# A change to a kernel

A Trainium2 kernel in raw Bass. Each change is traced through the code before it is run; then its result is given, and at the end why.

## The inputs

From the reference program:

~~~python
D_MODEL = 1024
BATCH = 1
SEQ = 256
DEPTH = 2
HEAD_DIM = 64
ROT_DIM = HEAD_DIM // 4
ROPE_THETA = 500000.0
NORM_EPS = 1e-6
Q_BLOCK = 128
D_FF = 2816
NEG_INF = -1e30
A_GROUPS = 4
A_CHUNK = 128
A_WIDTH = A_GROUPS * HEAD_DIM
B_HEADS = 12
B_KV_HEADS = 3
B_WIDTH = B_HEADS * HEAD_DIM
B_KV_WIDTH = B_KV_HEADS * HEAD_DIM
CMP_LEN = 32
CMP_STRIDE = 16
CMP_HIDDEN = 256
SLC_BLOCK = 64
SLC_TOPN = 8
WINDOW = 512
N_BRANCH = 3
FORCE_SCORE = 1e4
C_HEADS = 8
C_WIDTH = C_HEADS * HEAD_DIM
IDX_HEADS = 4
IDX_DIM = 32
IDX_ROT = IDX_DIM // 4
DSA_TOPK = 256
D_HEADS = 8
D_WIDTH = D_HEADS * HEAD_DIM
MOBA_BLOCK = 256
MOBA_TOPK = 3
EVEN_SPLITS = (2 * A_WIDTH, B_WIDTH) + (B_KV_WIDTH,) * 6 + (B_HEADS * N_BRANCH,)
ODD_SPLITS = (C_WIDTH, HEAD_DIM, HEAD_DIM, IDX_HEADS * IDX_DIM, IDX_DIM, IDX_HEADS, D_WIDTH, D_WIDTH, D_WIDTH)
EVEN_IN = sum(EVEN_SPLITS)
ODD_IN = sum(ODD_SPLITS)
MIX_OUT = A_WIDTH + B_WIDTH
N_EVEN = (DEPTH + 1) // 2
N_ODD = DEPTH // 2
RWKV_HEADS = 8
def setup_inputs(seed=0):
    out = dict(first_inputs(seed))
    for name, value in second_inputs(seed + 1).items():
        if name != "x":
            out[name + "_2"] = value
    return out
def setup_inputs(seed=0):
    import zlib
    import numpy as np
    out = dict(_drawn_inputs(seed))
    spreads = {}
    factors = {'rwkv_ln_g_2': 4.416,
     'rwkv_ln_b_2': 2.934,
     'vres_b_2': 81.53,
     'mla_q_norm_g_2': 8.0,
     'mla_kv_norm_g_2': 5.687,
     'mla_qk_norm_q_2': 8.0,
     'mla_qk_norm_k_2': 8.0,
     'gdn_norm_g_2': 3.225,
     'vres_mu_2': 8.0,
     'vres_down_2': 4.417,
     'vres_up_2': 4.374,
     'ple_norm_g_2': 2.668}
    for name, (base, spread) in spreads.items():
        noise = np.random.default_rng([zlib.crc32(name.encode()), seed]).standard_normal(out[name].shape)
        drawn = base * np.exp(spread * noise) if base else spread * noise
        out[name] = jnp.asarray(drawn.astype(out[name].dtype))
    for name, factor in factors.items():
        out[name] = (out[name] * factor).astype(out[name].dtype)
    return out
~~~

## The kernel

This version passes the check below. Parts that the changes do not touch are left out, as marked.

~~~python
from collections import namedtuple
from contextlib import ExitStack
import numpy as np
import concourse.bass as bass
from concourse import mybir
F32 = mybir.dt.float32
BF16 = mybir.dt.bfloat16
I32 = mybir.dt.int32
U32 = mybir.dt.uint32
ALU = mybir.AluOpType
ACT = mybir.ActivationFunctionType
AX = mybir.AxisListType.X
P = 128
S = 256
# ... lines 15 to 28 left out
def constant_table():
# ... lines 30 to 32 left out
    parts["ident"] = (row == col)
# ... lines 34 to 45 left out
    parts["ident_halves"] = halves(parts["ident"])
# ... lines 47 to 168 left out
def lay_out(inp):
# ... lines 170 to 173 left out
    a["consts"] = constant_table()[0]
# ... lines 175 to 211 left out
class Program:
    def __init__(self, nc, inp, tables):
        self.nc, self.inp = nc, inp
# ... lines 215 to 217 left out
        self.before = None
        sb = lambda name, n: self.ctx.enter_context(nc.sbuf_tensor(name, [P, n], F32))
        self.ring = sb("ring", RING)
        self.x_sb = sb("x_resid", TB * D)
        self.xT_sb = sb("xT_norm", KT * S)
        self.consts = sb("constants", inp["consts"].shape[1])
# ... lines 224 to 236 left out
        self.x = self.x_sb[:].rearrange("p (b d) -> p b d", b=TB)
        self.xT = self.xT_sb[:].rearrange("p (k t) -> p k t", k=KT)
        self.loads, self.queue = {}, nc.scalar
# ... lines 240 to 242 left out
        self.ident = self.const("ident")
    def const(self, name):
        at, n = self.const_at[name]
        return self.consts[:, at:at + n]
# ... lines 247 to 249 left out
    def load(self, name, dst, src, queue=None):
        if name not in self.loads:
            self.loads[name] = self.ctx.enter_context(self.nc.semaphore(f"loaded_{name}")), 0
        loaded, count = self.loads[name]
        (queue or self.queue).dma_start(dst, src).then_inc(loaded, 16)
        self.loads[name] = loaded, count + 16
    def load_row(self, dst, name, queue=None, group=None):
        at, n = self.row_at[name]
        self.load(group or name, dst, self.inp["rows"][0:1, at:at + n].to_broadcast([P, n]), queue)
    def wait_load(self, eng, *names):
        for name in names:
            eng.wait_ge(*self.loads[name])
    def phase(self):
        return Phase(self)
    def solo(self, engine, steps, loads=()):
# ... lines 265 to 272 left out
        self.prog = prog
# ... lines 274 to 292 left out
        self.prog.before = self
# ... lines 294 to 302 left out
    def __init__(self, prog, at=0):
        self.prog, self.at = prog, at
# ... lines 305 to 318 left out
        self.prog, self.pieces = prog, pieces
# ... lines 320 to 336 left out
def chunk_weights(prog, flat, widths, places, kt=KT):
# ... lines 338 to 356 left out
def transposes(prog, sources, dst, width=P, gains=None):
    n = len(sources)
    banks = [(b, min(4, n - 4 * b)) for b in range(-(-n // 4))]
    with prog.phase() as ph:
        bank_full, emptied = ph.semaphore("bank_full"), [ph.semaphore("emptied_by_scalar"), ph.semaphore("emptied_by_vector")]
        @ph.block.tensor
        def _(pe):
            for b, m in banks:
                if b >= 8:
                    pe.wait_ge(emptied[b % 2], (b - 8) // 2 + 1)
                for j in range(m):
                    last = pe.transpose(prog.psum[0:width, b % 8, j * P:(j + 1) * P], sources[4 * b + j],
                                        prog.ident)
# ... lines 370 to 389 left out
class Head:
    def __init__(self, prog, ph, xn, gain, scaled=True, rows=None, rstd=None):
        self.prog, self.xn, self.gain, self.scaled = prog, xn, gain, scaled
# ... lines 393 to 395 left out
    def on_tensor(self, pe):
        prog = self.prog
        src = self.xn if self.scaled else prog.x
        for j in range(4):
            for b in range(TB):
                if self.scaled:
                    pe.wait_ge(self.piece_scaled, TB * j + b + 1)
                for i in range(2):
                    k = 2 * j + i
                    last = pe.transpose(prog.psum[:, 4 + j, i * S + b * P:i * S + (b + 1) * P],
                                        src[:, b, k * P:(k + 1) * P], prog.ident)
# ... lines 407 to 411 left out
        prog = self.prog
# ... lines 413 to 426 left out
        prog = self.prog
# ... lines 428 to 433 left out
class Tail:
    def __init__(self, prog, ph, junk, order=None):
        self.prog, self.junk = prog, junk
# ... lines 437 to 439 left out
    def on_scalar(self, act):
        prog = self.prog
        act.activation(prog.warm, prog.ident[:, 0:1], ACT.Sqrt)
# ... lines 443 to 451 left out
        prog = self.prog
# ... lines 453 to 457 left out
class TwoNorms:
    def __init__(self, prog, ph, junk, order, gain, rows):
        self.prog, self.junk, self.order, self.gain, self.rows = prog, junk, order, gain, rows
# ... lines 461 to 463 left out
    def on_scalar(self, act):
        prog = self.prog
        act.activation(prog.warm, prog.ident[:, 0:1], ACT.Sqrt)
# ... lines 467 to 485 left out
        prog = self.prog
# ... lines 487 to 498 left out
def turn_block(prog, pe, block, bank):
    b, n = block
    for k in range(4):
        last = pe.transpose(prog.psum[:, bank, k * P:(k + 1) * P], prog.x[:, b, n * BANK + k * P:n * BANK + (k + 1) * P], prog.ident)
# ... lines 503 to 507 left out
class Exit:
    def __init__(self, prog, ph, junk, gain, banks, norm=True):
        self.prog, self.junk, self.gain, self.banks, self.norm = prog, junk, gain, banks, norm
# ... lines 511 to 515 left out
    def on_scalar(self, act):
        prog = self.prog
        if self.norm:
            act.activation(prog.warm, prog.ident[:, 0:1], ACT.Sqrt)
# ... lines 520 to 529 left out
    def __init__(self, prog, ph, junk, gain, banks, blocks=LAST_ROWS, norm=True):
        self.prog, self.junk, self.gain, self.banks, self.blocks, self.norm = prog, junk, gain, banks, blocks, norm
# ... lines 532 to 556 left out
        prog = self.prog
# ... lines 558 to 575 left out
def feed_forward(prog, weights, gain, factor=1.0, after=(), side=None, loads=None, meanwhile=None, fresh=False, exit_gain=None, then="rows", last_norm=None):
# ... lines 577 to 614 left out
    with prog.phase() as ph:
# ... lines 616 to 652 left out
        def _(pe):
            def gate_up(c, name):
                left, right = factors[name]
                a, w = x_of[left], gate_up_weights(c)[right]
                if name == "P1":
                    if c == 0:
                        weights.wait(pe, 0)
                    else:
                        weights.wait(pe, c + 1)
                    if c == 1:
                        pe.wait_ge(first_posted, 1)
                        pe.wait_ge(posted, posted_at(0, "u2"))
                    elif c:
                        pe.wait_ge(silu_ready, 2 * c - 1)
                if name == "P5" and c:
                    pe.wait_ge(posted, posted_at(c - 1, "up0"))
                if name == "P2" and c:
                    pe.wait_ge(p1_copied, c + 1)
                    pe.wait_ge(posted, posted_at(c, "u2"))
                if name == "P3":
                    if c == 0:
                        weights.wait(pe, 1)
                    pe.wait_ge(posted, posted_at(c, "up1"))
                if name in SUM_OF:
                    pe.wait_ge(summed, 4 * c + SUM_OF[name])
                if name in MIX_OF and c == 0:
                    pe.wait_ge(x_mixed_done, MIX_OF[name])
                bank = 5 if c == 0 and name == "P2" else UP_BANK[name]
                fresh = name != "P3" and not (name == "P2" and c)
                for k in range(KT // 2):
                    if c == 0 and k == 0 and name in ("P1", "P2"):
                        entry.wait_block(pe, FIRST_ROWS[name == "P2"])
                    last = pe.matmul(psum[:, bank, 0:GROUP], a[:, k, :], w[:, k, :], start=(fresh and k == 0),
                                     stop=(k == KT // 2 - 1), skip_group_check=True)
                last.then_inc(made, 1)
            def down(g, name):
                left, right = factors[name]
                if g == 0:
                    if name == "P1":
                        pe.wait_ge(silu_ready, 2 * total - 1)
                    elif name == "P4":
                        pe.wait_ge(posted, posted_at(total - 1, "gate1"))
                    elif name == "P3":
                        pe.wait_ge(posted, posted_at(total - 1, "up0"))
                if name == "P1":
                    weights.wait(pe, weights.down + g)
                    pe.wait_ge(copied, g + 1)
                if name in SUM_OF:
                    pe.wait_ge(down_summed, 4 * g + SUM_OF[name])
                if name in MIX_OF:
                    pe.wait_ge(mixed, 4 * g + MIX_OF[name])
                return pe.matmul(psum[:, DOWN_BANK[name], :], hidden_of(g)[left], down_weights(g)[right],
                                 start=(g == 0), stop=(g == total - 1), skip_group_check=True)
            prog.wait_load(pe, "ident")
            if fresh:
                prog.wait_load(pe, "x")
            entry.on_tensor(pe)
            for c in range(total):
                for name in order_of(c):
                    gate_up(c, name)
            for g in range(total - 2):
                for name in PRODUCTS:
                    last = down(g, name)
                last.then_inc(pair_used, 1)
                if side and 1 <= g <= 4:
                    side.half_on_tensor(pe, g - 1, TURN_BANK)
            for name in LAST_PRODUCTS:
                down(total - 2, name)
                down(total - 1, name).then_inc(acc_made, 1)
                if not last_norm:
                    if name == "P5":
                        tail.on_tensor(pe, 0)
                    elif name == "P7":
                        pe.wait_ge(p1_copied, total + 1)
                        tail.on_tensor(pe, 1)
        @ph.block.scalar
        def _(act):
            def place_blocks(c):
                act.wait_ge(turned, c + 1)
                of = up_blocks.rearrange("p i (f n) -> p (i f) n", f=2)
                for m in range(4):
                    for j in range(4):
                        last = act.activation(hT[strip(m), c, 0:4, strip(j)], of[strip(j), :, strip(m)], ACT.Copy)
# ... lines 736 to 742 stand in the diff
                act.wait_ge(made, made_at(c, "P1"))
                act.activation(p1, psum[:, UP_BANK["P1"], 0:GROUP], ACT.Copy).then_inc(p1_copied, 1)
                if c:
                    place_blocks(c - 1)
                    act.wait_ge(made, made_at(c, "P2"))
                    act.activation(silu[:, 0, :], psum[:, UP_BANK["P2"], 0:GROUP], ACT.Silu, scale=prog.rstd[:, 0:1]).then_inc(silu_ready, 1)
                else:
                    act.wait_ge(first_posted, 1)
                    act.wait_ge(entry.ready, 1)
                    act.activation(silu[:, 0, :], first_gate, ACT.Silu, scale=prog.rstd[:, 0:1]).then_inc(silu_ready, 1)
                act.wait_ge(posted, posted_at(c, "gate1"))
                act.activation(silu[:, 1, :], gate1, ACT.Silu, scale=prog.rstd[:, 1:2]).then_inc(silu_ready, 1)
            place_blocks(total - 1)
            if meanwhile:
                meanwhile.on_scalar(act)
            if side:
                for i in range(4):
                    side.half_on_scalar(act, i, TURN_BANK)
                side.root(act)
            act.wait_ge(acc_made, 1)
            act.activation(p1_wide, psum[:, DOWN_BANK["P1"], :], ACT.Copy).then_inc(p1_copied, 1)
            tail.on_scalar(act)
        @ph.block.gpsimd
        def _(pool):
            if side:
                side.scale_on_pool(pool)
        @ph.block.vector
        def _(dve):
            bank = lambda name: psum[:, UP_BANK[name], 0:GROUP]
            def mix_x(i):
                out, a, b, op = (("S1", "21", "22", ALU.add), ("S2", "S1", "11", ALU.subtract),
                                 ("S3", "11", "21", ALU.subtract), ("S4", "12", "S2", ALU.subtract))[i]
                if i in (1, 3):
                    dve.wait_ge(x_mixed_done, i)
                dve.tensor_tensor(x_of[out], x_of[a], x_of[b], op).then_inc(x_mixed_done, 1)
            def sum_up(c, i):
                w = gate_up_weights(c)
                out, a, b = (("T1", "12", "11"), ("T2", "22", "T1"), ("T3", "22", "12"), ("T4", "T2", "21"))[i]
                if i == 0:
                    if c == 0:
                        weights.wait(dve, 0)
                        weights.wait(dve, 1)
                    else:
                        weights.wait(dve, c + 1)
                elif i in (1, 3):
                    dve.wait_ge(summed, 4 * c + i)
                dve.tensor_tensor(w[out], w[a], w[b], ALU.subtract).then_inc(summed, 1)
            def sum_down(g, i):
                w = down_weights(g)
                out, a, b = (("T1", "12", "11"), ("T2", "22", "T1"), ("T3", "22", "12"), ("T4", "T2", "21"))[i]
                if i == 0:
                    weights.wait(dve, weights.down + g)
                    if g >= 2:
                        dve.wait_ge(pair_used, g - 1)
                elif i in (1, 3):
                    dve.wait_ge(down_summed, 4 * g + i)
                dve.tensor_tensor(w[out], w[a], w[b], ALU.subtract).then_inc(down_summed, 1)
            def sums_behind(c, i):
                if c < total - 1:
                    sum_up(c + 1, i)
                else:
                    sum_down(0, i)
            def mix_hidden(g):
                h = hidden_of(g)
                dve.wait_ge(copied, g + 1)
                for i, (out, a, b, op) in enumerate((("S1", "21", "22", ALU.add), ("S2", "S1", "11", ALU.subtract),
                                                     ("S3", "11", "21", ALU.subtract), ("S4", "12", "S2", ALU.subtract))):
                    if i in (1, 3):
                        dve.wait_ge(mixed, 4 * g + i)
                    dve.tensor_tensor(h[out], h[a], h[b], op).then_inc(mixed, 1)
            prog.wait_load(dve, "cols")
            if fresh:
                entry.on_vector(dve)
                sum_up(0, 0)
            else:
                sum_up(0, 0)
                entry.on_vector(dve)
            dve.wait_ge(entry.copied, len(entry.blocks))
            mix_x(0)
            entry.mean_on_vector(dve)
# ... lines 823 to 937 left out
def add_projection(prog, weights, sources, lhsT, junk, gain):
    with prog.phase() as ph:
# ... lines 940 to 944 left out
        def _(pe):
            for j in range(4):
                for i in range(2):
                    for b in range(TB):
                        k = 2 * j + i
                        last = pe.transpose(prog.psum[:, 4 + j, i * S + b * P:i * S + (b + 1) * P],
                                            sources[:, b, k * P:(k + 1) * P], prog.ident)
# ... lines 952 to 991 left out
def attention(prog, groups, mem):
# ... lines 993 to 1004 left out
    with prog.phase() as ph:
# ... lines 1006 to 1013 left out
        def _(pe):
# ... lines 1015 to 1031 left out
            def turn(i, g):
                pe.wait_ge(probs, i + 1)
                t = t_of(i, g)
                for x in range(2):
                    if i:
                        pe.wait_ge(turned_copied[x], i)
                    for j in range(g.half):
                        for c in range(g.blocks):
                            at = (j * g.blocks + c) * P
                            last = pe.transpose(psum[0:g.keys, 4 + x, at:at + P],
                                                t[:, x * g.half + j, c * P:c * P + g.keys], prog.ident)
# ... lines 1043 to 1142 left out
def causal_mask(prog, b):
    at, n = prog.const_at["hide_halves"]
    return prog.consts[:, at - b * n:at + n].bitcast(BF16)
# ... lines 1146 to 1156 left out
class RopeTables:
    def __init__(self, prog):
        self.prog = prog
        n1, n2 = prog.const_at["freq"][1], prog.const_at["freq2"][1]
        self.n1, self.n = n1, n1 + n2
        prog.cos = prog.rope[:, 0:TB * self.n].rearrange("p (b f) -> p b f", b=TB)
        prog.sin = prog.rope[:, TB * self.n:2 * TB * self.n].rearrange("p (b f) -> p b f", b=TB)
# ... lines 1164 to 1168 left out
    def on_vector(self, dve):
        prog, pos, angle, turns, r, wrapped, n, n1 = self.prog, self.pos, self.angle, self.turns, self.r, self.wrapped, self.n, self.n1
# ... lines 1171 to 1177 left out
        prog.wait_load(dve, "consts", "positions")
# ... lines 1179 to 1225 left out
def even_mixer(prog, w_in, w_out, w_next, exit_gain):
# ... lines 1227 to 1257 left out
    with prog.phase() as ph:
# ... lines 1259 to 1282 left out
        def _(pe):
# ... lines 1284 to 1300 left out
            def turn(bank, sources):
                for i, source in enumerate(sources):
                    for b in range(TB):
                        last = pe.transpose(psum[:, bank, i * S + b * P:i * S + (b + 1) * P], source(b), prog.ident)
                last.then_inc(turned, 1)
            def turn_sums():
                pe.wait_ge(sums_copied, 1)
                for t in range(2):
                    last = pe.transpose(psum[:, 5, t * P:(t + 1) * P], sums[:, t * P:(t + 1) * P], prog.ident)
# ... lines 1310 to 1371 left out
        def _(act):
# ... lines 1373 to 1407 left out
            act.activation(prog.warm, prog.ident[:, 0:1], ACT.Sigmoid)
# ... lines 1409 to 1430 left out
        def _(dve):
# ... lines 1432 to 1441 left out
            prog.wait_load(dve, "sgu_wT", "sgu_norm", "consts")
# ... lines 1443 to 1540 left out
def odd_mixer(prog, w_in, w_out, w_next, exit_gain):
# ... lines 1542 to 1558 left out
    hide = lambda b: prog.consts[:, at + P - b * P:at + S]
# ... lines 1560 to 1562 left out
    with prog.phase() as ph:
# ... lines 1564 to 1581 left out
        def _(pe):
# ... lines 1583 to 1597 left out
            def turn(bank, sources):
                for i, source in enumerate(sources):
                    for b in range(TB):
                        last = pe.transpose(psum[:, bank, i * S + b * P:i * S + (b + 1) * P], source(b), prog.ident)
# ... lines 1602 to 1746 left out
def chains(prog, layer, kept, o, merge_weights):
    r, g, psum = kept.r, kept.g, prog.psum
    at = prog.const_at["incl"][0]
    masks = prog.consts[:, at:at + 2 * P]
    incl, block16 = prog.const("incl"), prog.const("block16")
    hide, ident, ident32 = (prog.const(n).bitcast(BF16) for n in ("hide_halves", "ident_halves", "ident32_halves"))
# ... lines 1753 to 1769 left out
    prog.load(f"repeat{layer}", repeat.rearrange("p a b -> p (a b)"), prog.inp["repeat"])
# ... lines 1771 to 1798 left out
    with prog.phase() as ph:
# ... lines 1800 to 1823 left out
        def _(pe):
# ... lines 1825 to 1837 left out
            def decays(k):
                if k >= 2:
                    pe.wait_ge(gamma_done, 4 * (k - 1))
                pe.matmul(psum[:, 4 + k % 2, :], hide, spread(ident.unsqueeze(1), 4, P), start=True, stop=False, skip_group_check=True)
# ... lines 1842 to 1890 left out
            def turn(q):
# ... lines 1892 to 1896 left out
                for j in range(4):
                    last = pe.transpose(psum[:, row_bank[q // 4][q % 4], j * P:(j + 1) * P], x_t[:, 4 * q + j, :], prog.ident)
                last.then_inc(turned, 1)
            def first_to_32(c):
# ... lines 1901 to 1903 left out
                pe.matmul(out, ident, spread(ident32.unsqueeze(1), 16, 32), start=True, stop=False, skip_group_check=True)
# ... lines 1905 to 2367 left out
class BranchMemory:
    def __init__(self, prog, layer):
# ... lines 2370 to 2430 left out
        prog.load(f"lora{layer}", self.lora, prog.inp[f"lora_up{layer}"])
        if layer:
            prog.load("vres", flat(self.vres_down), prog.inp["vres_down"])
            prog.load("vres", self.vres_up[0:32], prog.inp["vres_up"])
        prog.load(f"mla{layer}", w_q, prog.inp[f"mla_q{layer}"])
        prog.load(f"mla{layer}", self.w_kv, prog.inp[f"mla_kv{layer}"])
# ... lines 2437 to 2445 left out
def prepare(prog, layer, feat, tok, gain, kept, v_first, normed=None):
    NOPE, PE_W, QK = 64, 32, 96
    psum, ident, cols = prog.psum, prog.ident, prog.col
# ... lines 2449 to 2471 left out
    with prog.phase() as ph:
# ... lines 2473 to 2508 left out
        def _(pe):
# ... lines 2510 to 2539 left out
            def turn(bank, src):
                for i in range(PAIRS):
                    last = pe.transpose(psum[:, bank, i * P:(i + 1) * P], src(i), ident)
# ... lines 2543 to 2607 left out
            for i in range(3):
                for b in range(TB):
                    last = pe.transpose(psum[:, 4 + i // 2, i % 2 * S + b * P:i % 2 * S + (b + 1) * P],
                                        z[:, b, i * P:(i + 1) * P], ident)
# ... lines 2612 to 2669 left out
            def turn_heads(n, bank):
                src = q_mla if n < 4 else k_mla
                for j in range(4):
                    last = pe.transpose(psum[0:QK, bank, j * P:(j + 1) * P], src[:, j % 2, 2 * (n % 4) + j // 2, :], ident)
# ... lines 2674 to 3022 left out
        self.prog, self.at = prog, 0
# ... lines 3024 to 3045 left out
def join_branches(prog, layer, kept, o, weights, small_loads, next_pieces, exit_gain=None):
    r, g, psum, ident = kept.r, kept.g, prog.psum, prog.ident
# ... lines 3048 to 3067 left out
    hidden_keys = lambda i: prog.consts[:, first + P - attended[i][0] * P:first + S]
# ... lines 3069 to 3077 left out
    with prog.phase() as ph:
# ... lines 3079 to 3108 left out
        def _(pe):
# ... lines 3110 to 3119 left out
            def turn(i):
                pe.wait_ge(probs, i + 1)
                b, at, n = attended[i]
                for x in range(2):
                    if i:
                        pe.wait_ge(turned_copied[x], i)
                    for j in range(n):
                        for c in range(b + 1):
                            to = (j * (b + 1) + c) * P
                            last = pe.transpose(psum[:, 2 + x, to:to + P], probs_of(i)[:, x * n + j, c * P:(c + 1) * P], ident)
# ... lines 3130 to 3154 left out
            def turn_branch(n):
# ... lines 3156 to 3167 left out
                for half in range(2):
                    for i in range(2):
                        for b in range(TB):
                            c = x * BANK + (2 * half + i) * P
                            last = pe.transpose(psum[:, o_bank(n) + half, i * S + b * P:i * S + (b + 1) * P], o[:, b, c:c + P], ident)
# ... lines 3173 to 3189 left out
            def turn_merged(j):
# ... lines 3191 to 3196 left out
                for half in range(2):
                    for i in range(2):
                        for b in range(TB):
                            c = (2 * half + i) * P
                            last = pe.transpose(psum[:, 6 + half, i * S + b * P:i * S + (b + 1) * P],
                                                gates[number[j, 0, b]][:, c:c + P], ident)
# ... lines 3203 to 3413 left out
class Mixture:
    def __init__(self, prog, stream, gain, side):
        self.prog, self.stream, self.gain, self.side = prog, stream, gain, side
# ... lines 3417 to 3425 left out
    def first_loads(self, sp):
        self.prog.load("router", self.router.rearrange("p k e -> p (k e)"), self.prog.inp["router"], sp)
# ... lines 3428 to 3433 left out
    def run(self):
        prog, stream, gain, side, mem, router, slot = (
            self.prog, self.stream, self.gain, self.side, self.mem, self.router, self.slot)
# ... lines 3437 to 3480 left out
        with prog.phase() as ph:
# ... lines 3482 to 3521 left out
            def _(pe):
# ... lines 3523 to 3598 left out
                def turn_weights(k):
                    pe.wait_ge(weighted, k + 1)
                    pe.wait_ge(down_taken, k * DOWNS + results_before[1])
                    for n in range(12):
                        q, r, b = n // 6, n // 2 % 3, n % 2
                        last = pe.transpose(psum[:, 3 + n // 4, n % 4 * P:(n % 4 + 1) * P], pick_w[:, b, q, r * P:(r + 1) * P], prog.ident)
# ... lines 3605 to 3857 left out
class Embedding:
    def __init__(self, prog, layer):
        self.prog, self.layer, self.loaded = prog, layer, False
    def load_first(self, queue, mem):
        prog, layer = self.prog, self.layer
        flat = lambda v: v.rearrange("p a b -> p (a b)")
        self.pT, self.proj, self.loaded = mem.take(2, S), mem.take(2, D), True
        prog.load(f"pT{layer}", flat(self.pT), prog.inp[f"pT{layer}"], queue)
        prog.load(f"ple_proj{layer}", flat(self.proj), prog.inp[f"ple_proj{layer}"], queue)
# ... lines 3867 to 3912 left out
        act.activation(self.squares, at, ACT.Square, scale=float(D ** -0.5),
                       accum_out=self.ssq[:, i // 2, i % 2:i % 2 + 1]).then_inc(self.summed, 1)
    def mean_on_vector(self, dve):
        dve.wait_ge(self.summed, 2 * TB)
        dve.scalar_tensor_tensor(self.scale, self.ssq[:, :, 0], EPS, self.ssq[:, :, 1], ALU.add, ALU.add).then_inc(self.mean_ready, 1)
    def root(self, act):
        act.wait_ge(self.mean_ready, 1)
        act.activation(self.scale, self.scale, ACT.Sqrt).then_inc(self.rooted, 1)
    def invert_on_vector(self, dve):
        dve.wait_ge(self.rooted, 1)
        dve.reciprocal(self.scale, self.scale).then_inc(self.inverted, 1)
    def scale_on_pool(self, pool):
        self.prog.wait_load(pool, f"ple_norm_g_2{self.layer}")
        pool.wait_ge(self.inverted, 1)
        for b in range(TB):
            pool.tensor_scalar(self.e[:, b, :], self.e[:, b, :], self.scale[:, b:b + 1], None, ALU.mult).then_inc(self.scaled, 1)
        for b in range(TB):
            pool.wait_ge(self.scaled, b + 1)
            pool.tensor_tensor(self.e[:, b, :], self.e[:, b, :], self.gain, ALU.mult).then_inc(self.scaled, 1)
        pool.wait_ge(self.scaled, 2 * TB)
    def add(self, weights, gates, junk, last, entered=False):
        prog, e = self.prog, self.e
        with prog.phase() as ph:
            bank_full, squashed, weighted = (ph.semaphore(n) for n in ("bank_full", "squashed", "weighted"))
            order = [(c, b) for c in range(2) for b in range(TB)]
            head = Entry(prog, ph, None, None, (6, 7), norm=False) if entered else Head(prog, ph, None, None, scaled=False)
            tail = Tail(prog, ph, junk, [(b, c) for c, b in order])
            @ph.block.tensor
            def _(pe):
                head.on_tensor(pe)
                for n, (c, b) in enumerate(order):
                    weights.wait(pe, c)
                    w = weights.buffer(c).rearrange("p (k n) -> p k n", k=KT)
                    for k in range(KT):
                        if n == 0 and not entered:
                            head.wait_k(pe, k)
                        elif n == 1 and entered and k % 4 == 0:
                            head.wait_block(pe, (1, k // 4))
                        last_mm = pe.matmul(prog.psum[:, n, :], prog.xT[:, k, b * P:(b + 1) * P], w[:, k, :],
                                            start=(k == 0), stop=(k == KT - 1))
                    last_mm.then_inc(bank_full, 1)
            @ph.block.scalar
            def _(act):
                if not entered:
                    head.on_scalar(act)
                for n, (c, b) in enumerate(order):
                    act.wait_ge(bank_full, n + 1)
                    act.activation(gates[:, b, c * BANK:(c + 1) * BANK], prog.psum[:, n, :], ACT.Sigmoid).then_inc(squashed, 1)
                if not last:
                    tail.on_scalar(act)
            @ph.block.vector
            def _(dve):
                head.on_vector(dve)
                for n, (c, b) in enumerate(order):
                    cols = slice(c * BANK, (c + 1) * BANK)
                    dve.wait_ge(squashed, n + 1)
                    dve.tensor_tensor(e[:, b, cols], e[:, b, cols], gates[:, b, cols], ALU.mult).then_inc(weighted, 1)
                    dve.wait_ge(weighted, n + 1)
                    dve.tensor_tensor(prog.x[:, b, cols], prog.x[:, b, cols], e[:, b, cols], ALU.add).then_inc(tail.added, 1)
                if not last:
                    tail.on_vector(dve)
            @ph.block.sync
            def _(sp):
                if last:
                    for n, (c, b) in enumerate(order):
                        cols = slice(c * BANK, (c + 1) * BANK)
                        sp.wait_ge(tail.added, n + 1)
                        sp.dma_start(prog.out[:, b, cols], prog.x[:, b, cols]).then_inc(prog.stored, 16)
                    sp.wait_ge(prog.stored, 16 * len(order))
def second_memory(prog):
    prog.arena_size -= PAIRS * S
    return prog.arena[:, prog.arena_size:prog.arena_size + PAIRS * S].rearrange("p (i t) -> p i t", i=PAIRS)
def second_weights(prog, layer):
    feat = chunk_weights(prog, prog.inp[f"feat_w{layer}"], FEAT_CHUNKS, (14336, 0, 8192, 14336, 0, 4096, 8192))
    tok = chunk_weights(prog, prog.inp[f"tok_w{layer}"], TOK_CHUNKS, (4096, 14336))
    return feat, tok, MergeWeights(prog, layer, 2 * 3 * BANK)
def build(nc, inp, tables, out):
    prog = Program(nc, inp, tables)
    with prog.ctx:
        at, n = prog.const_at["ident"]
# ... lines 3993 to 4001 stand in the diff
        ev_out, od_out = (chunk_weights(prog, inp[n], OUT_CHUNKS, (8192, 12288)) for n in ("ev_out_w", "od_out_w"))
        seconds = [second_weights(prog, i) for i in range(2)]
        prog.out = out.rearrange("p (b d) -> p b d", b=TB)
        prog.stored = prog.ctx.enter_context(nc.semaphore("stored"))
        def even_loads(sp):
            at = prog.even_weights
            prog.load("sgu_wT", at[:, 8576:9088], inp["sgu_wT"], sp)
            prog.load_row(at[:, 9088:9344], "sgu_norm", sp)
# ... lines 4010 to 4015 stand in the diff
        feed_forward(prog, ffn[1], prog.col("ffn2_norm0"), 0.5, after=((ffn[2], 0), (ffn[2], 1), (ffn[2], 2)),
                     exit_gain=prog.col("ffn1_norm1"))
        feed_forward(prog, ffn[2], prog.col("ffn1_norm1"), 0.5, after=((od_in, 0), (od_in, 1)), exit_gain=prog.col("mix_norm1"))
        odd_mixer(prog, od_in, od_out, ffn[3], prog.col("ffn2_norm1"))
        gain = Arena(prog, prog.arena_size - D).take(D)
        prog.load_row(gain, "final_norm")
        normed = Arena(prog, LAST_NORM_AT).take(TB, D)
        feed_forward(prog, ffn[3], prog.col("ffn2_norm1"), 0.5, after=((seconds[0][0], 0), (seconds[0][0], 1)), last_norm=(gain, normed))
        v_first = second_memory(prog)
        for i in range(2):
            feat, tok, mer = seconds[i]
            embedding = Embedding(prog, i)
            prog.queue = nc.sync
            kept = BranchMemory(prog, i)
            prog.queue = nc.scalar
            o = kept.o
            prepare(prog, i, feat, tok, prog.col(f"norm_mix_g_2{i}"), kept, v_first, None if i else normed)
            chains(prog, i, kept, o, mer)
            if i == 0:
                ple_w = chunk_weights(prog, inp["ple_gate0"], OUT_CHUNKS, (4096, 8192))
                join_branches(prog, i, kept, o, mer, None, lambda sp, branch_sum: [ffn[4].start(sp, n) for n in range(2)],
                              prog.col("norm_ffn_g_20"))
                feed_forward(prog, ffn[4], prog.col("norm_ffn_g_20"), after=((ple_w, 0), (ple_w, 1)),
                             side=embedding, then="plain")
                seconds[1][0].prefetch(0, 1)
            else:
                mixture = Mixture(prog, inp["moe_w"], prog.col("norm_ffn_g_21"), embedding)
                join_branches(prog, i, kept, o, mer, mixture.first_loads, mixture.first_units, prog.col("norm_ffn_g_21"))
                mixture.run()
                ple_w = mixture
            mem = Arena(prog, 12288)
            embedding.add(ple_w, mem.take(TB, D), mem.take(2, BANK), i == 1, i == 0)
        prog.before.ctx.close()
def kernel(**inputs):
    import concourse.bacc as bacc
    from concourse.bass_utils import run_bass_kernel_spmd
    nc = bacc.Bacc("TRN2", target_bir_lowering=False, num_devices=1)
    arrays = {f"in_{k}": v for k, v in lay_out(inputs).items()}
    aps = {k[3:]: nc.dram_tensor(k, v.shape, mybir.dt.from_np(v.dtype), kind="ExternalInput").ap()
           for k, v in arrays.items()}
    out = nc.dram_tensor("out", (P, TB * D), F32, kind="ExternalOutput").ap()
    tables = constant_table()[1], column_table(inputs)[1], row_table(inputs)[1]
    build(nc, aps, tables, out)
    got = run_bass_kernel_spmd(nc, [arrays], core_ids=[0]).results[0]["out"]
    return got.reshape(P, TB, D).transpose(1, 0, 2).reshape(1, S, D)
~~~

## The check

Each version is built for the chip and then run in the instruction-level simulator with its race detector on. The run must end, and the outputs must be finite and agree with the reference within bounds. A version can fail by a data race, a semaphore race, a deadlock, NaN or inf, wrong values, a read of memory that it has not written, or a refusal by the build. The simulator fills memory that was never written with NaN and refuses most reads of bytes that still belong to an earlier tile.

## Change 1, to the kernel above

~~~diff
--- before.py
+++ after.py
@@ -736,7 +736,7 @@
                 last.then_inc(copied, 1)
             prog.wait_load(act, "cols")
             if fresh:
-                prog.wait_load(act, "x")
+                prog.wait_load(act, "ident", "x")
                 act.activation(prog.warm, prog.ident[:, 0:1], ACT.Sqrt)
             entry.on_scalar(act)
             for c in range(total):
@@ -3993,9 +3993,8 @@
         assert at == 0
         prog.load("ident", prog.consts[:, 0:n], inp["consts"][:, 0:n], nc.sync)
         prog.load("cols", prog.cols[:], inp["cols"])
-        prog.load("x", prog.x_sb[:], inp["x"], nc.sync)
+        prog.load("x", prog.x_sb[:], inp["x"])
         prog.load("positions", prog.positions, inp["positions"])
-        prog.load("consts", prog.consts[:, n:], inp["consts"][:, n:])
         ffn = [ffn_weights(prog, inp["ffn_w"], FF_PAIRS * i, FF_PAIRS, ("low", "low", "third", "low", "fifth")[i]) for i in range(5)]
         ev_in = chunk_weights(prog, inp["ev_in_w"], EVEN_CHUNKS, (12288, 0, 4096, 8192))
         od_in = chunk_weights(prog, inp["od_in_w"], ODD_CHUNKS, (8192, 12288, 0, 4096))
@@ -4010,6 +4009,7 @@
             prog.load("cmp_w1", at[:, 0:8192], inp["cmp_w1"], sp)
             prog.load("cmp_w2", at[:, 8192:8576], inp["cmp_w2"], sp)
         ffn[0].prefetch(0, 1, 2, 3)
+        prog.load("consts", prog.consts[:, n:], inp["consts"][:, n:], nc.sync)
         feed_forward(prog, ffn[0], prog.col("ffn1_norm0"), 0.5, after=((ev_in, 0), (ev_in, 1)), loads=even_loads,
                      meanwhile=RopeTables(prog), fresh=True, exit_gain=prog.col("mix_norm0"))
         even_mixer(prog, ev_in, ev_out, ffn[1], prog.col("ffn2_norm0"))
~~~

### Trace

1. The diff, in order.
 - Hunk 1, ScalarE in `feed_forward` under `fresh`: `wait_load(act, "x")` becomes `wait_load(act, "ident", "x")`. It touches semaphores `loaded_ident` and `loaded_x`.
 - Hunk 2, `build`: the `x` load loses its `nc.sync` argument, and the `consts` load of columns `n:` is removed from its place after `positions`.
 - Hunk 3, `build`: the `consts` load returns after `ffn[0].prefetch(0, 1, 2, 3)`, issued on `nc.sync`. It writes `prog.consts[:, n:]` and increments `loaded_consts`.

2. Which queue does `x` now use? `load` issues `(queue or self.queue).dma_start`, and the constructor sets `self.loads, self.queue = {}, nc.scalar`. So the ScalarE queue carries `cols`, `x`, `positions`, and the sync queue carries `ident` and later `consts`. Each destination is SBUF and each source is DRAM, so both HWDGE queues can carry them. Source and destination shapes are unchanged.

3. Semaphore values. The first `load` of a name makes `loaded_{name}` with count 0, attaches `then_inc(loaded, 16)` and records 16. The names `ident`, `cols`, `x`, `positions` and `consts` are each loaded once in the printed code. Every wait for them asks for 16, which is the full count. The Trainium skill's DMA page says that only the full 16 shows that all data landed, and that a shared semaphore between in-flight DMAs is the hazard. Here each transfer has its own, so on either queue its full 16 still means that its own data landed.

4. Could ScalarE read `ident` before it lands? The warm-up reads `prog.ident[:, 0:1]`. With `x` on a different queue, a wait on `x` alone would say nothing about `ident`. Hunk 1 adds `wait_ge(loaded_ident, 16)` in front of that read. The same page says that completion is not FIFO per issuing engine, so this explicit wait carries the order rather than the queue. On the tensor side, `prog.wait_load(pe, "ident")` followed by `prog.wait_load(pe, "x")` stands before `entry.on_tensor(pe)`.

5. Who else reads `x` early? ScalarE waits for 16 on `loaded_x` before `entry.on_scalar(act)`. VectorE waits for `cols`, then runs `entry.on_vector`; the body is omitted. Its printed follow-up waits on `entry.copied`, and `mix_x(0)` reads the transposed operands in `x_of`, behind that wait. The change removes no wait on `x`, and no printed reader used the old sync queue as its proof of arrival except the warm-up handled in step 4.

6. Does `n` still mean the ident width at the new call? It is set by `at, n = prog.const_at["ident"]`, with `at` 0. In between, `for n in ("ev_out_w", "od_out_w")` is a generator expression and `for i in range(5)` is a list comprehension, so neither rebinds the outer name. `even_loads` assigns `at` in its own scope. The destination is thus `consts[:, n:]` in both places, disjoint from the columns `0:n` written by `ident` and read by the transposes. A rebound `n` would have opened a gap or overlap; scoping excludes it.

7. Is `"consts"` registered before a wait asks for it? `wait_load` indexes `self.loads[name]`, which would raise an error for an absent name. The load precedes `feed_forward(prog, ffn[0], ...)` in trace order. The first printed consumer is `RopeTables.on_vector`, with `prog.wait_load(dve, "consts", "positions")`. `even_mixer` waits for `consts` on VectorE too. Later masks in `odd_mixer`, `chains` and `join_branches` are read in later phases, after those waits. The lines at 1164-1177 are partly omitted; the printed wait precedes the omitted remainder of `on_vector`.

8. Can the later issue hang? Prefetched pieces are the first four of `ffn[0]`, issued before any phase runs; the prefetch body is left out, and so is the queue it uses. The new `consts` DMA has no wait of its own in the printed code, and its completion does not depend on compute. ScalarE issues three transfers and then enters its block; its waits are met by DMAs already issued on sync and scalar. VectorE meets `consts` inside the feed-forward's meanwhile work, so a late arrival only delays it.

9. Space and aliasing: no tile or semaphore is added, and `consts`, `x_sb`, `cols` and the ring are separate SBUF tensors.

10. Forecast: no race, hang or unwritten read follows from the printed lines. The riskiest new relation is ScalarE's warm-up read of `ident` with `x` on another queue, and the added `"ident"` wait closes it. The remaining doubt lies in omitted readers of `consts` in the first phase.

Verdict before the run: it passes the check (chance of passing: 92 in 100).

### Result

The version passed the check. It also gave the right result on a Trainium2 chip.

## Why change 1 passed

A near version failed with a data race:

~~~text
RaceCondition: Single-core race (core 0)
READ(constants) without proper synchronization with prior op WRITE(constants) that updates loaded_ident to 16, but this READ only waited on loaded_ident >= 0. The prior op is SDMA packets on HWDGE queue of SP (qSPDynamicHW) engines 0,1,2,3,4,5,6,7,8,9,10,11,12,13,14,15 (#0 on engine 0).
Prior Instruction I-49 :  SP DMACopy out=[dt.float32@constants_set:[[2238, 128], [1, 128]]] in=[dt.float32@in_consts_set:[[2238, 128], [1, 128]]] queue=qSPDynamicHW mode=Copy oob_is_err=True cce_op=AluOpType.bypass single_packet=False ant_dge_precooked=True  update:S[loaded_ident]+=16
[cut]
~~~

From that version to this one:

~~~diff
--- before.py
+++ after.py
@@ -737,5 +737,5 @@
             prog.wait_load(act, "cols")
             if fresh:
-                prog.wait_load(act, "x")
+                prog.wait_load(act, "ident", "x")
                 act.activation(prog.warm, prog.ident[:, 0:1], ACT.Sqrt)
             entry.on_scalar(act)
~~~

The easiest place to break is ScalarE's first read of the identity: `act.activation(prog.warm, prog.ident[:, 0:1], ACT.Sqrt)`. Before the change, `ident` and `x` were both issued on `nc.sync`, `ident` first, and of these two ScalarE waited only for `x`. That kernel passed, likely because the checker accepted the later full count on the same queue as covering the earlier load. The change moves `x` to the default `nc.scalar` queue, so a wait on `loaded_x` no longer says anything about `loaded_ident`. The added name in `prog.wait_load(act, "ident", "x")` gives ScalarE its own wait for 16.

The near version lacks just that name. Its message shows a READ of `constants` that "only waited on loaded_ident >= 0" against the SP write of 128 columns that brings `loaded_ident` to 16. The reader's instruction is cut off; likely it is this warm-up. The deciding rule: the full count of a load on another queue does not by itself cover an earlier load; the DMA skill page says that the order to rely on is the completion semaphore, and that only its full 16 means that the data has landed; the message reports a read without that wait.

The rest holds too: TensorE waits for `ident` and `x`, later `prog.ident` reads on ScalarE follow the same wait, and `consts` is registered before `feed_forward` asks for it. The simulator and a chip run both came out right.

The trace in hindsight. The forecast was right. Step 4 decided it: the added wait, not the queue, orders the `ident` read, and the near version's message confirms this.

Step 7 is false in "the printed wait precedes the omitted remainder of `on_vector`": seven left-out lines, 1171 to 1177, stand before `prog.wait_load(dve, "consts", "positions")`, and only those from 1179 on follow it.

Steps 5, 8 and 9 rested in part on left-out lines: the body of `entry.on_vector`, the prefetch with its queue, the call of the meanwhile work on VectorE and the allocation of `cols`. The passing run settles the doubt about early readers of `consts` for the simulated program.

To carry over. When a DMA is moved to another issuing queue, find every reader that waited only on it yet also read an earlier load from its old queue, and check that each such reader is now ordered after that load's full count, as by a wait on that load's own semaphore.
